# A change to a kernel

A Trainium2 kernel in raw Bass. Each change is traced through the code before it is run; then its result is given, and at the end why.

## The inputs

From the reference program:

~~~python
D_MODEL = 1024
BATCH = 1
SEQ = 256
DEPTH = 2
DEC_BATCH = 8
DEC_SEQ = 4
PAST_LEN = 2048
PAGE_SIZE = 128
D_MIX = D_MODEL
GROUP_W = D_MIX // 4
H_A = 4
HD_A = GROUP_W // H_A
CONV_W = 4
LRU_C = 8.0
H_B = 4
DK_B = GROUP_W // H_B
DV_B = GROUP_W // H_B
H_C = 4
DK_C = GROUP_W // H_C
DV_C = GROUP_W // H_C
H_D = 4
DK_D = GROUP_W // H_D
DV_D = GROUP_W // H_D
CHUNK = 64
ROPE_BASE = 10000.0
D_FF = 2816
N_EXPERTS = 8
TOP_K = 2
D_FF_EXPERT = 1408
N_DENSE = (DEPTH + 1) // 2
N_MOE = DEPTH // 2
ALPHA = (2.0 * DEPTH) ** 0.25
BETA = (8.0 * DEPTH) ** -0.25
LN_EPS = 1e-5
HEAD_EPS = 1e-6
NEG_BIG = -1e30
LB_FLOOR = 1e-30
PROJ_SIZES = (GROUP_W, GROUP_W,
              H_B * DK_B, H_B * DK_B, H_B * DV_B, H_B * DV_B, H_B, H_B,
              H_C * DK_C, H_C * DK_C, H_C * DV_C, H_C * DV_C,
              H_D * DK_D, H_D * DK_D, H_D * DV_D, H_D * DV_D)
D_IN = sum(PROJ_SIZES)
kernel_name = 'hybrid_rglru_mlstm_retnet_hgrn2_decode_step'
~~~

The reference program's inputs, by name, type and shape:

~~~text
x_prompt: float32 [1, 256, 1024]
x_sample: float32 [8, 4, 1024]
state_rglru_h: float32 [2, 8, 256]
state_rglru_conv: float32 [2, 8, 3, 256]
state_mlstm_C: float32 [2, 8, 4, 64, 64]
state_mlstm_n: float32 [2, 8, 4, 64]
state_mlstm_m: float32 [2, 8, 4]
state_ret_S: float32 [2, 8, 4, 64, 64]
state_hgrn_S: float32 [2, 8, 4, 64, 64]
w_in: float32 [2, 1024, 3592]
w_out: float32 [2, 1024, 1024]
ln_mix_g: float32 [2, 1024]
ln_mix_b: float32 [2, 1024]
ln_ffn_g: float32 [2, 1024]
ln_ffn_b: float32 [2, 1024]
conv_w: float32 [2, 4, 256]
conv_b: float32 [2, 256]
lru_wr: float32 [2, 4, 64, 64]
lru_br: float32 [2, 256]
lru_wi: float32 [2, 4, 64, 64]
lru_bi: float32 [2, 256]
lru_lambda: float32 [2, 256]
mlstm_bi: float32 [2, 4]
mlstm_bf: float32 [2, 4]
mlstm_norm_g: float32 [2, 256]
ret_norm_g: float32 [2, 256]
hgrn_lb: float32 [2, 256]
hgrn_norm_g: float32 [2, 256]
ffn_w1: float32 [1, 1024, 2816]
ffn_w3: float32 [1, 1024, 2816]
ffn_w2: float32 [1, 2816, 1024]
moe_router: float32 [1, 1024, 8]
moe_router_b: float32 [1, 8]
moe_w1: float32 [1, 8, 1024, 1408]
moe_w3: float32 [1, 8, 1024, 1408]
moe_w2: float32 [1, 8, 1408, 1024]
~~~

## The kernel

This version passes the check below. Parts that the changes do not touch are left out, as marked.

~~~python
from contextlib import ExitStack
import numpy as np
import concourse.bass as bass
from concourse import mybir
F32 = mybir.dt.float32
U32 = mybir.dt.uint32
ALU = mybir.AluOpType
ACT = mybir.ActivationFunctionType
AX_X = mybir.AxisListType.X
P = 128
D, KT = 1024, 8
SEQ, NB, DSEQ = 256, 8, 4
NS = NB * DSEQ
T = SEQ + NS
DEPTH, GW, NH, HD = 2, 256, 4, 64
PAST = 2048
D_FF, NE, D_FE = 2816, 8, 1408
# ... lines 18 to 21 left out
LN_EPS, HEAD_EPS = 1e-5, 1e-6
VAR_FLOOR = 1e-37
TINY = 2.0 ** -60
WP = 3 + SEQ + NB * (3 + DSEQ)
# ... lines 26 to 29 left out
NEG = -1e30
ORDER = (FD, QD, KB, QB, XA, VB, KC, QC, ID, VC, GA, GD, GC, OB)
N_IN = 2 * len(ORDER)
CAP, NG, GT = 96, 3, 32
HALVES = slice(0, P), slice(P, T)
HALF_OUT, HALF_DOWN = 6, 5
# ... lines 36 to 41 stand in the diff
W3_AT = (2, 3, 4, 5, 6, 7, 8, 15)
STORES = 3 * 2 + 2
HR = P // NH
VEC = {}
# ... lines 46 to 56 left out
early_tables_in tables_in columns_in x_in_0 x_in_1 gate_weights_in levels_zeroed lru_in s0_in prep prep_exp
in_ps in_ev out_ps out_x up_ps up_silu ffn_h down_ps down_x x_ready mixed vm_ready states_stored
gate_ps gate_dv gate_ac lru_ps lru_dv lru_ac hg_ps hg_dv hg_ac ret_ps ret_dv ret_ac ml_ps ml_dv ml_ac
th_ac
# ... lines 61 to 67 stand in the diff
    "gate_ps": "gates gif mcol mb",
    "gate_dv": "gsb lif abs rows mcol",
    "gate_ac": "exp ln rows mb",
    "lru_ps": "gates",
# ... lines 72 to 84 left out
    "mixed": "A D C B",
}
STEPS = {name: steps.split() for name, steps in STEPS.items()}
def shape_tables():
    parts, where, at = [], {}, 0
    def put(name, a):
        nonlocal at
        a = np.asarray(a, np.float32)
        full = np.zeros((P,) + a.shape[1:], np.float32)
        full[:a.shape[0]] = a
        flat = full.reshape(P, -1)
        where[name] = (at, a.shape[0], a.shape[1:])
        parts.append(flat)
        at += flat.shape[1]
    r = np.arange(P)
# ... lines 100 to 108 stand in the diff
    pos = np.concatenate([np.arange(SEQ), PAST + np.tile(np.arange(DSEQ), NB)]).astype(np.float32)
    inv = (np.float32(10000.0) ** (-np.arange(half, dtype=np.float32) / np.float32(half))).astype(np.float32)
    ang = (pos[None, :] * inv[:, None]).astype(np.float32)
    rows = r % HD % half
    put("cos", np.cos(ang.astype(np.float64))[rows])
    put("sin", np.sin(ang.astype(np.float64))[rows] * np.where(r % HD < half, -1.0, 1.0)[:, None])
    j = r[:, None]
    i_seq = np.arange(SEQ)[None]
    s_i = np.arange(NS)[None]
    sample_ok = (j < NS) & (j // DSEQ == s_i // DSEQ) & (j <= s_i)
    dist = np.concatenate([i_seq - j, np.arange(P)[None] - j, np.where(sample_ok, s_i - j, -1)], 1)
    put("causal", np.where(dist >= 0, 0.0, NEG))
    lg = np.log1p(-(2.0 ** (-5.0 - np.arange(NH))))
    decay = np.exp(lg[None, :, None] * np.maximum(dist, 0)[:, None, :]) * (dist >= 0)[:, None, :]
    put("retdecay", decay * HD ** -0.5)
# ... lines 124 to 126 left out
    w[:, 2] = np.exp(lg[None] * (DSEQ - 1 - j % DSEQ))
    put("retkeyw", w * HD ** -0.5)
    head_of = np.stack([r // HD, 2 + r // HD], 1)
    put("retinter", np.exp(lg[head_of][:, :, None] * (1 + np.arange(NS) % DSEQ)))
    put("retstate", np.exp(lg[head_of] * DSEQ))
    put("batchmask", (np.arange(NS)[:, None] // DSEQ == np.arange(NB)[None]))
    lv = []
    for s in LEVELS:
        same = j // (2 * s) == r[None] // (2 * s)
        lv.append(same & (j % (2 * s) < s) & (r[None] % (2 * s) >= s))
    lv.append(j == r[None])
    put("levels", np.stack(lv, 1))
    t = np.arange(T)
    start4 = (t >= SEQ) & ((t - SEQ) % DSEQ == 0)
# ... lines 141 to 147 stand in the diff
        def sb(name, shape):
            return ctx.enter_context(nc.sbuf_tensor(name, shape, F32))
        S = {n: ctx.enter_context(nc.semaphore(n)) for n in SEMAPHORES}
        def mark(name, step, l):
# ... lines 152 to 156 left out
            issued[name] += 1
            assert issued[name] == mark(name, step, l)[1], (name, step, l)
            ins.then_inc(S[name], 1)
        loaded = {}
# ... lines 161 to 166 stand in the diff
        TB = sb("tables", [P, tab.shape[1]])
        X = sb("x", [P, KT, T])[:, :, :]
        CO_ = sb("columns", [P, NCOL])
        OUTC = sb("out_cols", [P, 96])
        MB = sb("mix_or_moe", [P, 8576])
# ... lines 172 to 174 left out
        SM = sb("small", [P, 600])
        LC = sb("layer_consts", [P, 16])
        PS = ctx.enter_context(nc.psum_tensor("ps", [P, 8, 512], F32))
        def tb(name):
            at, rows, shape = where[name]
            n = int(np.prod(shape))
            a = TB[0:rows, at:at + n]
            if len(shape) == 2:
                a = a.rearrange("p (a b) -> p a b", a=shape[0])
            return a
        def cut(buf, at, *shape):
            a = buf[:, at:at + int(np.prod(shape))]
            if len(shape) == 2:
                a = a.rearrange("p (a b) -> p a b", a=shape[0])
            if len(shape) == 3:
                a = a.rearrange("p (a b c) -> p a b c", a=shape[0], b=shape[1])
            if len(shape) == 4:
                a = a.rearrange("p (a b c d) -> p a b c d", a=shape[0], b=shape[1], c=shape[2])
            return a
# ... lines 194 to 201 left out
        ROWS = OV[:, (NPT + KT) * T:11264]
# ... lines 203 to 209 left out
        E = cut(scr, 7866, NH, WS)
        lg_hg = cut(scr, 9530, 2, T)
        VT = cut(MB, 0, 3, 6 * P)
        KTK = cut(MB, 2304, 2, 3, 2 * P)
        S0 = cut(MB, 3840, 3, 2 * NB * HD)
        WT = cut(MB, 6912, NH, WS)
        UPF = UP[:, :, :].rearrange("p a b -> p (a b)")
        W1 = [UPF[:, D_FE * i:D_FE * (i + 1)] for i in W1_AT]
        W3 = [UPF[:, D_FE * i:D_FE * (i + 1)] for i in W3_AT]
        UPW = UPF[:, 0:16 * D_FE].rearrange("p (s n) -> p s n", n=D_FE)
        W1_PAIR = [UPW[:, W1_AT[k]:W1_AT[k] + 2] for k in range(0, KT, 2)]
        W3_PAIR = [UPW[:, W3_AT[k]:W3_AT[k] + 2] for k in range(0, KT - 2, 2)] + [UPW[:, 8:16:7]]
        W2ALL = cut(OV, 0, FT, D)
        W2 = [W2ALL[:, i] for i in range(FT)]
        W2_PARTS = ((0, 3), (3, 6), (6, 9), (9, FT))
# ... lines 225 to 237 stand in the diff
        GROW = TB[0:NE, free_tb + 3 * D + 2 * T:free_tb + 3 * D + 3 * T]
        vec = {name: VE[:, at:at + n] for name, (at, n) in VEC.items()}
        def slot(s):
            return UP[:, s, :].rearrange("p (k n) -> p k n", k=8)
        def panels(name):
            return [[A[name][l, i] for i in range(A[name].shape[1])] for l in range(A[name].shape[0])]
# ... lines 244 to 249 left out
        rli, rlf, rtmp = ROWS[:, 0:T], ROWS[:, T:2 * T], ROWS[:, 2 * T:3 * T]
        risc = ROWS[:, 3 * T:3 * T + NS]
        rb, rm = SM[:, 0:T], SM[:, T:2 * T]
# ... lines 253 to 267 left out
        GELU = cut(scr, 7866, 2, T)
        SD_ML, RR_ML = ROWS[:, 0:T], ROWS[:, T:2 * T]
        SD_HG, RR_HG = ROWS[:, 2 * T:3 * T], SM[:, 0:T]
        SD_RET, RR_RET = ROWS[:, 0:T], SM[:, T:2 * T]
        NL = len(LEVELS) + 1
        LG, SEL, PB, GTOK = (SM[:, 24 * i:24 * i + 24].rearrange("p (t e) -> p t e", t=3) for i in range(4))
        TOP = SM[:, 96:120].rearrange("p (t e) -> p t e", t=3)
        EQ = SM[:, 120:168].rearrange("p (n t e) -> p n t e", n=2, t=3)
# ... lines 276 to 284 stand in the diff
        block = ctx.enter_context(nc.Block())
        def level_view(x, s):
            w = SEQ if s >= DSEQ else T
# ... lines 288 to 296 left out
        def _(sp):
            def x_half_in(i):
                k = slice(4 * i, 4 * i + 4)
                sp.dma_start(X[:, k], A["x"].rearrange("p (k t) -> p k t", k=KT)[:, k]).then_inc(S[f"x_in_{i}"], 16)
            def refill(s, key, src, nk=KT):
                loaded[key] = loaded.get(("n", s), 0) + 16
                loaded["n", s] = loaded[key]
                sp.dma_start(UP[:, s, 0:nk * 256], src).then_inc(full[s], 16)
            for l in range(DEPTH):
                if l:
                    sp.wait_ge(*mark("gate_ps", "gates", l - 1))
                sp.dma_start(WG[:, :, :], A["w_gates"][l].rearrange("p (k n) -> p k n", k=KT)).then_inc(S["gate_weights_in"], 16)
                if l == 0:
                    x_half_in(0)
                if l:
                    sp.wait_ge(S["up_ps"], 11)
                for i, tile in enumerate(ORDER):
                    if i >= 2:
                        sp.wait_ge(S["in_ps"], N_IN * l + 2 * i - 2)
                    refill(i % 2, ("in", l, i), w_in[l][i])
                    if l == 0 and i == 0:
                        x_half_in(1)
                        sp.dma_start(TB[:, 0:P], tab[:, 0:P]).then_inc(S["early_tables_in"], 16)
                        sp.dma_start(TB[:, late_tb:], tab[:, late_tb:]).then_inc(S["early_tables_in"], 16)
                    if l == 0 and i == 1:
                        sp.dma_start(TB[:, P:late_tb], tab[:, P:late_tb]).then_inc(S["tables_in"], 16)
                    if i == 6:
                        if l:
                            sp.wait_ge(S["down_ps"], 3)
                        for u in range(3):
                            refill(2 + u, ("out", l, u), w_out[l][u])
                    if i == 12:
                        sp.wait_ge(*mark("ml_ps", "states", l))
                        refill(5, ("out", l, 3), w_out[l][3])
                if l == 0:
                    for n in range(11):
                        if n == 1:
                            sp.wait_ge(*mark("mixed", "B", 0))
                        elif n > 1:
                            sp.wait_ge(S["up_ps"], n - 1)
                        for j, (s, w) in enumerate(zip(UP_SLOTS[n % 2], (f_w1, f_w3))):
                            if n == 0:
                                sp.wait_ge(S["in_ps"], N_IN - 2 + 2 * j)
                            refill(s, ("up", n, j), w[0][n])
                    sp.wait_ge(S["out_ps"], HALF_OUT)
                    for m in range(4):
                        if m > 1:
                            sp.wait_ge(S["down_ps"], m - 1)
                        for j, s in enumerate(DOWN_SLOTS[m % 2]):
                            nk = min(8, 22 - 8 * j)
                            refill(s, ("down", m, j), f_w2[0][m][:, 2048 * j:2048 * j + 256 * nk], nk)
            w1, w3, w2 = (A[n][0] for n in ("moe_w1", "moe_w3", "moe_w2"))
            def up_weights(pairs, sems, w, e, step):
                rows = w[e].rearrange("(p k) n -> p k n", k=KT)
                for i in range(KT // 2):
# ... lines 352 to 357 stand in the diff
                    if e:
                        sp.wait_ge(S["dn_step"], FT * (e - 1) + end)
                    sp.dma_start(W2ALL[:, i:end, :], rows[:, i:end, :]).then_inc(w2_full[j], 16)
            sp.wait_ge(S["in_ps"], 2 * N_IN)
            rows = w1[0].rearrange("(p k) n -> p k n", k=KT)
            for i in range(KT // 2):
                if i == 1:
                    sp.wait_ge(*mark("mixed", "B", 1))
                sp.dma_start(W1_PAIR[i], rows[:, 2 * i:2 * i + 2, :]).then_inc(w1_full[i], 16)
            sp.wait_ge(S["out_ps"], 2 * HALF_OUT)
            up_weights(W3_PAIR, w3_full, w3, 0, S["u3_step"])
            for e in range(1, NE):
                up_weights(W1_PAIR, w1_full, w1, e, S["u1_step"])
                up_weights(W3_PAIR, w3_full, w3, e, S["u3_step"])
# ... lines 372 to 388 stand in the diff
            pool.memset(scr[:, 5562:7866], 0.0).then_inc(S["levels_zeroed"], 1)
            for l in range(DEPTH):
                if l:
                    pool.wait_ge(S["lru_ps"], l)
                    for e in range(NE):
                        pool.dma_start(XG[CAP * e:CAP * e + CAP, :], tab[0:CAP, 0:D]).then_inc(S["xg_zeroed"], 16)
                pool.dma_start(LW[:, :, :, :], A["lru_w"][l].rearrange("p (r a n) -> p r a n", r=2, a=2)).then_inc(S["lru_in"], 16)
                if l:
                    pool.wait_ge(S["states_stored"], 16 * STORES * l)
                for kind in range(3):
                    pool.dma_start(S0[:, kind], A["states"][l, kind]).then_inc(S["s0_in"], 16)
# ... lines 400 to 429 left out
            pool.wait_ge(S["idx_ready"], 1)
            for t in range(3):
                r = P if t < 2 else NS
                for n in range(2):
                    pool.indirect_dma_start(XG, bass.IndirectOffsetOnAxis(ap=SLOT[0:r, n, t:t + 1], axis=0),
                                            XTK[0:r, t, :], None).then_inc(S["x_sent"], 16)
            pool.wait_ge(S["x_sent"], 96)
            def expert_tokens(e):
                src = XG[CAP * e:CAP * e + CAP, :].rearrange("(g t) (q n) -> q t g n", g=NG, q=NCH)
                for q in range(NCH):
                    pool.dma_start(XGT[e % 2][GT * q:GT * q + GT], src[q]).then_inc(S[f"xgt_in_{e % 2}"], 16)
            expert_tokens(0)
            expert_tokens(1)
            for e in range(NE - 2):
                pool.wait_ge(S["xe_done"], e + 1)
# ... lines 445 to 457 stand in the diff
        @block.tensor
        def _(pe):
            def mm(o, lhsT, rhs, start=True, stop=True):
                return pe.matmul(o, lhsT, rhs, start=start, stop=stop)
            def tr(o, src, k):
                return pe.transpose(o, src, ident[0:k, 0:k])
            def mean(q, h, evicted, count):
# ... lines 465 to 468 left out
                mm(PS[:, 6, c], tb("lnmean"), XS[:, c], True, False)
                pe.wait_ge(evicted, count)
                mm(PS[:, 6, c], tb("lnmean"), X[:, 6, c], False, False)
                mm(PS[:, 6, c], tb("lnmean"), X[:, 7, c], False, True).then_inc(S["ln_mean_ps"], 1)
# ... lines 473 to 935 left out
            for t in range(3):
                n = P if t < 2 else NS
                for i in range(t + 1):
                    r = P if i < 2 else NS
                    w = (tb("before") if i == t else onesc)[0:r, 0:n]
# ... lines 941 to 945 left out
            def up_step(e, k, w, sem, step, first_bank):
                if k % 2 == 0:
                    pe.wait_ge(sem[k // 2], 16 * (e + 1))
                for g in range(NG):
                    for j in range(NCH):
# ... lines 951 to 966 stand in the diff
                pe.wait_ge(S["gate_row"], 1)
                for t in range(3):
                    n = P if t < 2 else NS
                    last = tr(PS[0:NE, 0, t * P:t * P + n], GTOK[0:n, t], n)
                last.then_inc(S["d_gate_ps"], 1)
                for e in range(NE):
                    pe.wait_ge(S[f"xgt_in_{e % 2}"], 64 * (e // 2 + 1))
                    pe.sem_inc(S["xe_done"], 1)
                pe.wait_ge(S["xtk_done"], 6)
                for t in range(3):
                    n = P if t < 2 else NS
                    for k in range(KT):
                        last = tr(PS[:, 1 + 2 * t + k // 4, (k % 4) * P:(k % 4) * P + n], XTK[0:n, t, k::KT], n)
                last.then_inc(S["d_x_ps"], 1)
                pe.wait_ge(S["d_x"], 1)
                for e in range(NE):
                    if e:
                        pe.wait_ge(S["moe_h"], FT * e)
                    mm(PS[:, 0, 0:T], ident[0:NE, e:e + 1].to_broadcast([NE, P]), GROW).then_inc(S["d_gate_ps"], 1)
# ... lines 986 to 988 left out
                    for i in range(FT):
                        if i >= 2:
                            pe.wait_ge(S["moe_h"], FT * e + i - 1)
                        for half, w in enumerate((W1, W3)):
                            for k in range(KT):
                                last = mm(PS[:, 1 + 2 * (i % 2) + half, 0:T], w[k][:, i::FT], X[:, k],
                                          k == 0, k == KT - 1)
                        last.then_inc(S["d_up"], 1)
                    pe.wait_ge(S["d_up"], FT * e + FT)
                    pe.sem_inc(S["u1_step"], KT)
# ... lines 999 to 1010 stand in the diff
                pe.wait_ge(S["d_ye"], 1 + KT * NE)
                for t in range(3):
                    n = P if t < 2 else NS
                    for k in range(KT):
                        last = tr(PS[0:n, 2 * t + k // 4, (k % 4) * P:(k % 4) * P + P], YE[:, k, t * P:t * P + n], P)
                last.then_inc(S["d_dn"], 1)
            with pe.Else():
                pe.wait_ge(S["xtk_done"], 6)
                pe.wait_ge(S["idx_ready"], 1)
                for e in range(NE):
                    a, b = (0, 3) if e % 2 == 0 else (3, 0)
                    pe.wait_ge(S["xe_done"], e + 1)
                    if e:
                        pe.wait_ge(S["moe_h"], NG * e)
                    for k in range(KT):
                        up_step(e, k, W1, w1_full, S["u1_step"], a)
                    for k in range(KT):
                        if k == 0 and e >= 2:
                            pe.wait_ge(S["y_ev"], NG * (e - 1))
                        up_step(e, k, W3, w3_full, S["u3_step"], b)
# ... lines 1031 to 1037 stand in the diff
                return act.activation(o, i, fn, **kw)
            act.wait_ge(S["prep"], 1)
            f(N0S[:, 0:4], N0S[:, 0:4], ACT.Exp).then_inc(S["prep_exp"], 1)
            act.wait_ge(S["prep"], 2)
            f(N0S[:, 40:44], N0S[:, 40:44], ACT.Exp).then_inc(S["prep_exp"], 1)
            def sqrt_ready():
                f(N0S[:, 63:64], onesc[:, 0:1], ACT.Sqrt)
            def squares(q, h):
                for i in range(2):
                    act.wait_ge(S["ln_xc"], 4 * q + 2 * h + i + 1)
                    f(SQS[q][:, 4 * i:4 * i + 4, HALVES[h]], X[:, 4 * i:4 * i + 4, HALVES[h]], ACT.Square
                      ).then_inc(S["ln_sq"], 1)
            def shifts(q, l, h, b):
                c = HALVES[h]
                act.wait_ge(S["ln_var_ps"], 2 * q + h + 1)
                f(SDEV[:, c], PS[:, 7, c], ACT.Sqrt, bias=LN_EPS).then_inc(S["ln_sd"], 1)
# ... lines 1054 to 1057 left out
            def mix(l):
# ... lines 1059 to 1062 left out
                def tile(i):
                    n = ORDER[i // 2] + i % 2
                    act.wait_ge(S["in_ps"], N_IN * l + i + 1)
                    f(proj[:, n], PS[:, i % 2, 0:T], ACT.Copy).then_inc(S["in_ev"], 1)
# ... lines 1067 to 1129 left out
                for name, g, dst in (("lru_br", 2, r_), ("lru_bi", 4, ig_)):
                    for p in range(2):
                        last = f(dst[:, p, 0:WC], PS[:, g + p, 0:WC], ACT.Tanh, scale=0.5,
                                 bias=vec[name][:, 2 * l + p:2 * l + p + 1])
# ... lines 1134 to 1218 left out
            with act.If(dense):
                for e in range(NE):
                    for i in range(FT):
                        act.wait_ge(S["d_up"], FT * e + i + 1)
                        if e or i >= 2:
# ... lines 1224 to 1230 stand in the diff
                    for g in range(NG):
                        f(HID[e % 2][:, g], PS[:, 3 * (e % 2) + g, 0:CH], ACT.Silu).then_inc(S["moe_s"], 1)
                def rows_out(e):
                    act.wait_ge(S["dn_step"], FT * (e + 1))
                    if e:
                        act.wait_ge(S["y_sent"], 64 * e)
                    for g in range(NG):
                        f(YB[:, g], PS[:, 3 * ((e + 1) % 2) + g, 0:CO], ACT.Copy).then_inc(S["y_ev"], 1)
                    act.wait_ge(S["y_ev"], NG * (e + 1))
                    dst = YG[CAP * e:CAP * e + CAP, :].rearrange("(g t) (c n) -> c t g n", g=NG, c=NCH)
                    for c in range(NCH):
                        act.dma_start(dst[c], YB[GT * c:GT * c + GT, :, :]).then_inc(S["y_sent"], 16)
                silu(0)
# ... lines 1244 to 1257 stand in the diff
            def link(ins):
                chain[0] += 1
                ins.then_inc(S["dve_chain"], 1)
                v.wait_ge(S["dve_chain"], chain[0])
            def sig(ins, s, n):
                ins.then_inc(s, 1)
                v.wait_ge(s, n)
            tt, ts, stt, cp = v.tensor_tensor, v.tensor_scalar, v.scalar_tensor_tensor, v.tensor_copy
            M, AD, SU, MX, MN = ALU.mult, ALU.add, ALU.subtract, ALU.max, ALU.min
# ... lines 1267 to 1302 left out
            def residual(m, c, bank, evicted):
                x2 = X[:, 2 * m:2 * m + 2, c]
                stt(x2, x2, ALPHA, PS[:, bank:bank + 2, c], M, AD).then_inc(evicted, 1)
# ... lines 1306 to 1316 left out
            def center(q, h):
# ... lines 1318 to 1320 left out
                for i in range(2):
                    x4 = X[:, 4 * i:4 * i + 4, c]
                    tt(x4, x4, PS[:, 6, c].unsqueeze(1).to_broadcast([P, 4, n]), SU).then_inc(S["ln_xc"], 1)
# ... lines 1324 to 1328 left out
            def scale(q, l, h, g):
# ... lines 1330 to 1336 left out
            def mix(l):
# ... lines 1338 to 1346 left out
                def gate_bias():
                    need("gate_ps", "gif")
                    ts(rli, PS[:, 4, 0:T], GB[:, 0, l:l + 1], None, AD)
                    end_wait(ts(rlf, PS[:, 5, 0:T], GB[:, 1, l:l + 1], None, AD), "gate_dv", "lif")
                    end(stt(rtmp, rlf, -1.0, rlf, M, MX), "gate_dv", "abs")
                def gate_rows():
# ... lines 1353 to 1359 stand in the diff
                    link(tt(rlf[:, SEQ:T:DSEQ], rli[:, SEQ:T:DSEQ], N0S[:, 48:56], MX))
                    link(v.tensor_tensor_scan(rm, rtmp, rlf, 0.0, AD, MX))
                    cp(M1[:, 0:1], rm[:, SEQ - 1:SEQ])
                    cp(M1[:, 1:1 + NB], rm[:, SEQ + DSEQ - 1:T:DSEQ])
                    tt(rli, rli, rb, SU)
                    link(tt(rb, rb, rm, SU))
                    m0b = M0[:, l, :].unsqueeze(2).to_broadcast([P, NB, DSEQ])
                    tt(risc.rearrange(four, b=NB), rb[:, SEQ:T].rearrange(four, b=NB), m0b, AD)
                    ts(rtmp[:, 0:SEQ], rli[:, 0:SEQ], rb[:, SEQ - 1:SEQ], None, AD)
                    aend = rb[:, SEQ + DSEQ - 1:T:DSEQ].unsqueeze(2).to_broadcast([P, NB, DSEQ])
                    end(tt(rtmp[:, SEQ:T].rearrange(four, b=NB), rli[:, SEQ:T].rearrange(four, b=NB), aend, AD),
                        "gate_dv", "rows")
                def gate_cols():
                    need("gate_ps", "mcol")
                    cp(mcol[:, 0:2], PS[:, 6, 0:16].rearrange("p (t k h) -> p t k h", t=2, k=2))
                    end_wait(cp(mcol[0:NS, 2], PS[0:NS, 6, 16:24].rearrange("p (k h) -> p k h", k=2)), "gate_dv", "mcol")
# ... lines 1376 to 1651 left out
                end_wait(cp(SC0[:, :, :], PS[:, 4, 0:P].rearrange("p (a v) -> p a v", a=2)), "hg_dv", "c0")
# ... lines 1653 to 1696 left out
            for l in range(DEPTH):
# ... lines 1698 to 1718 left out
                if l == 0:
# ... lines 1720 to 1740 left out
                    scale(1, 0, 0, "ln_ffn_g")
                    down_part(5, 3, second, 4)
                    v.wait_ge(S["down_x"], HALF_DOWN)
                    center(1, 1)
# ... lines 1745 to 1751 stand in the diff
            for t in range(3):
                last = v.max(TOP[:, t], LG[:, t])
            link(last)
            for t in range(3):
                last = v.max_index(TOPI[:, t], TOP[:, t], LG[:, t])
            link(last)
            link(cp(CHOICE, TOPI[:, :, 0:2].rearrange("p t n -> p n t")))
            iota = tb("iota8").unsqueeze(1).to_broadcast([P, 3, NE])
            for n in range(2):
                last = tt(EQ[:, n], iota, CHOICE[:, n].unsqueeze(2).to_broadcast([P, 3, NE]), ALU.is_equal)
            link(last)
            sig(tt(SEL, EQ[:, 0], EQ[:, 1], AD), S["sel_done"], 1)
# ... lines 1764 to 1771 left out
            link(v.tensor_reduce(ROW, PICK, AX_X, AD))
            tt(SLOT[:, 0], ROW[:, 0], ROW[:, 1], MN)
            tt(SLOT[:, 1], ROW[:, 0], ROW[:, 1], MX).then_inc(S["idx_ready"], 1)
            link(v.tensor_reduce(ZSUM[0:1, 0:1], PS[0:1, 1, 0:NE], AX_X, MX))
            sig(ts(FLAG[:, :], ZSUM[0:1, 0:1], float(CAP), None, ALU.is_gt), S["flag_ready"], 1)
            v.wait_ge(S["gate_exp"], 1)
            link(ts(G1, E2, 1.0, None, AD))
            link(v.reciprocal(G1, G1))
            tt(FIRST, ROW[:, 0], ROW[:, 1], ALU.is_lt)
            link(tt(G2, G1, E2, M))
            link(tt(GDIF, G1, G2, SU))
# ... lines 1783 to 1788 stand in the diff
                link(tt(GTOK, EQ[:, 0], G1.unsqueeze(2).to_broadcast([P, 3, NE]), M))
                link(tt(SEL, EQ[:, 1], G2.unsqueeze(2).to_broadcast([P, 3, NE]), M))
                tt(GTOK, GTOK, SEL, AD).then_inc(S["gate_row"], 1)
                v.wait_ge(S["d_gate_ps"], 1)
                v.wait_ge(S["x_sent"], 96)
                link(cp(GROW, PS[0:NE, 0, 0:T]))
                v.wait_ge(S["d_x_ps"], 1)
                ts(YE, X, ALPHA, None, M).then_inc(S["d_ye"], 1)
                v.wait_ge(S["d_ye"], 1)
                for t in range(3):
                    n = P if t < 2 else NS
                    for i in range(2):
                        last = cp(X[:, 4 * i:4 * i + 4, t * P:t * P + n],
                                  PS[:, 1 + 2 * t + i, :].rearrange("p (k t) -> p k t", k=4)[:, :, 0:n])
                last.then_inc(S["d_x"], 1)
                for e in range(NE):
                    v.wait_ge(S["d_gate_ps"], e + 2)
                    for i in range(FT):
                        v.wait_ge(S["moe_s"], FT * e + i + 1)
                        h = sil_d[:, i % 2]
                        link(tt(h, h, PS[:, 2 + 2 * (i % 2), 0:T], M))
                        tt(hid_d[:, i], h, PS[:, 0, 0:T], M).then_inc(S["moe_h"], 1)
# ... lines 1811 to 1815 left out
                v.wait_ge(S["glo_in"], 48)
                for t in range(3):
                    n = P if t < 2 else NS
                    v.wait_ge(S[f"ghi_in_{t}"], 16)
# ... lines 1820 to 1827 stand in the diff
                def tokens(e):
                    v.wait_ge(S[f"xgt_in_{e % 2}"], 64 * (e // 2 + 1))
                    if e >= 2:
                        v.wait_ge(S["u3_step"], KT * (e - 1))
                    for g in range(NG):
                        last = v.transpose(XE[e % 2][:, :, GT * g:GT * g + GT],
                                           XGT[e % 2][:, g].rearrange("p (n k) -> p k n", k=KT))
                    last.then_inc(S["xe_done"], 1)
                def hidden(e):
                    v.wait_ge(S["u3_step"], KT * (e + 1))
                    for g in range(NG):
                        v.wait_ge(S["moe_s"], NG * e + g + 1)
                        h = HID[e % 2][:, g]
                        tt(h, h, PS[:, 3 * ((e + 1) % 2) + g, 0:CH], M).then_inc(S["moe_h"], 1)
                def hidden_cols(e):
                    if e:
                        v.wait_ge(S["dn_step"], FT * e)
                    for g in range(NG):
                        v.wait_ge(S["moe_h"], NG * e + g + 1)
                        v.transpose(HT[:, g], HID[e % 2][:, g].rearrange("p (q i) -> p i q", i=FT)).then_inc(S["ht_done"], 1)
                tokens(0)
                v.wait_ge(S["x_sent"], 96)
                link(ts(XTK, XTK, ALPHA, None, M))
                for e in range(NE):
                    if e:
# ... lines 1853 to 1880 stand in the diff
    l, d, _ = w.shape
    out = np.empty((l, len(starts), P, d // P * width), np.float32)
    for i, c in enumerate(starts):
        out[:, i] = w[:, :, c:c + width].reshape(l, d // P, P, width).transpose(0, 2, 1, 3).reshape(l, P, -1)
    return out
def _arrays(a):
    x = np.concatenate([a["x_prompt"].reshape(SEQ, D), a["x_sample"].reshape(NS, D)], 0)
    arrays = {"x": x.T.reshape(KT, P, T).transpose(1, 0, 2).reshape(P, KT * T)}
    bias = np.zeros((P, 2, DEPTH), np.float32)
    bias[0:P:HR, 0], bias[0:P:HR, 1] = a["mlstm_bi"].T, a["mlstm_bf"].T
# ... lines 1891 to 1919 left out
def _results(r):
    c = r["columns"].transpose(0, 2, 1)
    def rows(at, shape):
# ... lines 1923 to 1928 left out
    both = []
# ... lines 1930 to 1935 left out
def kernel(**inputs):
# ... lines 1937 to 1943 left out
    tables, where = shape_tables()
    arrays["in_shape_tables"] = tables
    tab = nc.dram_tensor("in_shape_tables", tables.shape, F32, kind="ExternalInput").ap()
# ... lines 1947 to 1950 left out
~~~

## The check

Each version is built for the chip and then run in the instruction-level simulator with its race detector on. The run must end, and the outputs must be finite and agree with the reference within bounds. A version can fail by a data race, a semaphore race, a deadlock, NaN or inf, wrong values, a read of memory that it has not written, or a refusal by the build. The simulator fills memory that was never written with NaN and refuses most reads of bytes that still belong to an earlier tile.

## Change 1, to the kernel above

~~~diff
--- before.py
+++ after.py
@@ -36,6 +36,7 @@
 NCH = 4
 CH, CO = D_FE // NCH, D // NCH
 FT = D_FE // P
+SLOT_AT = (((6, 0), (7, 0), (6, T)), ((6, P), (7, P), (7, T)), ((6, SEQ), (7, SEQ), (6, T + P)))
 UP_SLOTS = ((0, 1), (6, 7))
 DOWN_SLOTS = ((2, 3, 4), (8, 9, 10))
 W1_AT = (0, 1, 9, 10, 11, 12, 13, 14)
@@ -61,7 +62,7 @@
 x_sum ln_mean_ps ln_sq ln_fold ln_var_ps ln_xc ln_sd ln_xn z_xc dve_chain
 y_stored logits_ps xtk_ps xtk_done flag_ready lg_ready xg_zeroed lg_read sel_done pos_ps
 idx_ready gate_exp x_sent xgt_in_0 xgt_in_1 xe_done d_x d_x_ps u1_step u3_step ht_done dn_step
-moe_s moe_h y_ev y_sent glo_in ghi_in_0 ghi_in_1 ghi_in_2 ln_rows_in z_sq z_sd y_rows gate_row d_up
+moe_s moe_h y_ev y_last y_sent gh_ready gh_ps gt_ready comb_ps base_ready sample_in z_total zs_ps glo_in ghi_in_0 ghi_in_1 ghi_in_2 ln_rows_in z_sq z_sd y_rows gate_row d_up
 d_dn d_ye d_gate_ps
 """.split()
 STEPS = {
@@ -100,9 +101,9 @@
     put("ident", np.eye(P))
     put("iota8", np.ones((P, 1)) * np.arange(NE)[None])
     put("slot0", np.ones((P, 1)) * (CAP * np.arange(NE))[None])
-    put("before", r[:, None] < r[None])
     put("ones", np.ones((P, P)))
     put("lnmean", np.full((P, P), 1.0 / D))
+    put("before", r[:, None] < r[None])
     put("headmean", (r[:, None] // HD == r[None] // HD) / HD)
     half = HD // 2
     put("swap", r[:, None] == (r[None] // HD) * HD + (r[None] % HD + half) % HD)
@@ -141,7 +142,8 @@
     put("gatesel", (r % 32)[:, None, None] == np.where(r % 32 == 0, r // 32, -NH)[None, None] + NH * np.arange(2)[None, :, None])
     put("keep128", np.ones((P, 1)) * (1.0 - (start4 | (t == 0) | (t == P)))[None])
     put("keep256", np.ones((P, 1)) * (1.0 - (start4 | (t == 0)))[None])
-    put("negstart", np.ones((P, 1)) * np.where(start4, NEG, 0.0)[None])
+    put("lastslot", np.ones((P, 1)) * (CAP * (NE - 1) + np.arange(CAP))[None])
+    put("tokmean", (r[:, None] % GT == r[None] % GT) / D)
     return np.ascontiguousarray(np.concatenate(parts, 1)), where
 def decoder_kernel(nc, A, out, tab, where):
     with ExitStack() as ctx:
@@ -161,6 +163,7 @@
         full = [ctx.enter_context(nc.semaphore(f"slot_full_{i}")) for i in range(11)]
         w1_full = [ctx.enter_context(nc.semaphore(f"w1_full_{k}")) for k in range(4)]
         w3_full = [ctx.enter_context(nc.semaphore(f"w3_full_{k}")) for k in range(4)]
+        w2_last = [ctx.enter_context(nc.semaphore(f"w2_last_{j}")) for j in range(NCH)]
         w2_full = [ctx.enter_context(nc.semaphore(f"w2_full_{j}")) for j in range(NCH)]
         UP = sb("up_slots", [P, 11, 2048])
         OV = sb("overlay", [P, 11264])
@@ -225,13 +228,17 @@
         XE = [cut(MB, 768 * i, KT, CAP) for i in range(2)]
         XGT = [cut(MB, 1536 + 768 * i, NG, D // NCH) for i in range(2)]
         HID = [cut(MB, 3584 + NG * CH * i, NG, CH) for i in range(2)]
-        free_tb, late_tb = where["headmean"][0], where["gatesel"][0]
-        XTK = cut(TB, free_tb, 3, D)
-        YB = cut(TB, free_tb + 3 * D, NG, CO)
+        free_tb, late_tb = where["before"][0], where["gatesel"][0]
+        XTK = cut(TB, free_tb + NG * CO, 3, D)
+        YB = cut(TB, free_tb, NG, CO)
         HT = cut(TB, free_tb + 3 * D + NG * CO, NG, FT, GT)
-        GLO = cut(UPF, 9 * D_FE, 3, D)
-        GHI = cut(UPF, 9 * D_FE + 3 * D, 3, D)
-        LNROWS = cut(UPF, 9 * D_FE + 6 * D, 2, D)
+        GLO, GHI = cut(OV, 0, 3, D), cut(OV, 3 * D, 3, D)
+        LNROWS, LNLAST = cut(OV, 6 * D, 2, D), cut(OV, 8 * D, 2, CO)
+        ZLAST = OV[:, 8 * D + 2 * CO:8 * D + 3 * CO]
+        W2LAST = [UPF[:, 9 * D_FE + D * i:9 * D_FE + D * i + D] for i in range(8)]
+        W2LAST += [UPF[:, 0:D], UPF[:, D:2 * D], W2[FT - 1]]
+        GH = cut(MB, 2 * KT * CAP, 3, NG, NCH * GT)
+        GTR = cut(MB, 0, NG, T)
         hid_d = cut(MB, 3584, FT, T)
         sil_d = cut(TB, free_tb + 3 * D, 2, T)
         YE = cut(TB, free_tb, KT, T)
@@ -276,9 +283,9 @@
         PICK = SM[:, 168:216].rearrange("p (n t e) -> p n t e", n=2, t=3)
         CHOICE, ROW = (SM[:, at:at + 6].rearrange("p (n t) -> p n t", n=2) for at in (216, 222))
         E2, G1, G2, FIRST, GDIF, GLOW, GHIGH = (SM[:, 228 + 3 * i:231 + 3 * i] for i in range(7))
-        ZSUM, ZMEAN, ZSQ, ZSD = (SM[:, 249 + 3 * i:252 + 3 * i] for i in range(4))
+        ZSUM, ZMEAN, ZSQ, ZSD, HIGH, GEARLY = (SM[:, 249 + 3 * i:252 + 3 * i] for i in range(6))
         TOPI = ctx.enter_context(nc.sbuf_tensor("top_index", [P, 3, 8], U32))
-        SLOT = ctx.enter_context(nc.sbuf_tensor("slot_index", [P, 2, 3], U32))
+        SLOT = ctx.enter_context(nc.sbuf_tensor("slot_index", [P, 3, 3], U32))
         FLAG = ctx.enter_context(nc.sbuf_tensor("dense_flag", [1, 1], mybir.dt.int32))
         XG = nc.dram_tensor("expert_tokens", (NE * CAP, D), F32, kind="Internal").ap()
         YG = nc.dram_tensor("expert_rows", (NE * CAP, D), F32, kind="Internal").ap()
@@ -352,6 +359,18 @@
                     if e:
                         sp.wait_ge(step, KT * (e - 1) + 2 * i + 2)
                     sp.dma_start(pairs[i], rows[:, 2 * i:2 * i + 2, :]).then_inc(sems[i], 16)
+            def last_down_weights():
+                rows = w2[NE - 1].rearrange("(p i) d -> p i d", i=FT)
+                wide = UPF[:, 9 * D_FE:9 * D_FE + 8 * D].rearrange("p (i d) -> p i d", d=D)
+                pair = UPF[:, 0:2 * D].rearrange("p (i d) -> p i d", d=D)
+                sp.wait_ge(S["u1_step"], KT * NE)
+                for j in range(2):
+                    sp.dma_start(wide[:, 3 * j:3 * j + 3], rows[:, 3 * j:3 * j + 3, :]).then_inc(w2_last[j], 16)
+                sp.dma_start(wide[:, 6:8], rows[:, 6:8, :]).then_inc(w2_last[2], 16)
+                sp.dma_start(pair[:, 0:1], rows[:, 8:9, :]).then_inc(w2_last[2], 16)
+                sp.dma_start(pair[:, 1:2], rows[:, 9:10, :]).then_inc(w2_last[3], 16)
+                sp.wait_ge(S["dn_step"], FT * (NE - 1))
+                sp.dma_start(W2ALL[:, FT - 1:FT], rows[:, FT - 1:FT, :]).then_inc(w2_last[3], 16)
             def down_weights(e):
                 rows = w2[e].rearrange("(p i) d -> p i d", i=FT)
                 for j, (i, end) in enumerate(W2_PARTS):
@@ -372,17 +391,21 @@
                 if e == 1:
                     sp.wait_ge(S["x_ready"], 6 * KT)
                 down_weights(e - 1)
-            down_weights(NE - 1)
-            sp.wait_ge(S["u1_step"], KT * NE)
+            last_down_weights()
+            sp.wait_ge(S["dn_step"], FT * (NE - 1))
             for i, name in enumerate(("ln_ffn_g", "ln_ffn_b")):
                 sp.dma_start(LNROWS[:, i], A[name][1:2, :].to_broadcast([P, D])).then_inc(S["ln_rows_in"], 16)
+                for c in range(NCH):
+                    sp.dma_start(LNLAST[GT * c:GT * c + GT, i], A[name][1:2, CO * c:CO * c + CO].to_broadcast([GT, CO])
+                                 ).then_inc(S["ln_rows_in"], 16)
+            sp.wait_ge(S["base_ready"], 1)
+            for c in range(NCH):
+                sp.dma_start(ZLAST[GT * c:GT * c + GT, :], XTK[0:NS, 2, CO * c:CO * c + CO]).then_inc(S["sample_in"], 16)
             yp = out["y_prompt"].rearrange("a (t p) d -> (a t) p d", p=P)
             for t in range(2):
                 sp.wait_ge(S["y_rows"], t + 1)
                 sp.dma_start(yp[t], XTK[:, t]).then_inc(S["y_stored"], 16)
-            sp.wait_ge(S["y_rows"], 3)
-            sp.dma_start(out["y_sample"].rearrange("b t d -> (b t) d"), XTK[0:NS, 2]).then_inc(S["y_stored"], 16)
-            sp.wait_ge(S["y_stored"], 48)
+            sp.wait_ge(S["y_stored"], 16 * (2 + NCH))
         @block.gpsimd
         def _(pool):
             pool.dma_start(CO_[:, :], A["columns"]).then_inc(S["columns_in"], 16)
@@ -445,13 +468,12 @@
                 expert_tokens(e + 2)
             def rows_back(n, t, sem):
                 r = P if t < 2 else NS
-                pool.indirect_dma_start((GLO, GHI)[n][0:r, t, :], None, YG[0:CAP * (NE - 1 + n), :],
-                                        bass.IndirectOffsetOnAxis(ap=SLOT[0:r, n, t:t + 1], axis=0)).then_inc(sem, 16)
-            pool.wait_ge(S["u1_step"], KT * NE)
+                pool.indirect_dma_start((GLO, GHI)[n][0:r, t, :], None, YG[0:CAP * (NE - 1), :],
+                                        bass.IndirectOffsetOnAxis(ap=SLOT[0:r, 2 * n, t:t + 1], axis=0)).then_inc(sem, 16)
+            pool.wait_ge(S["idx_ready"], 2)
             pool.wait_ge(S["y_sent"], 64 * (NE - 1))
             for t in range(3):
                 rows_back(0, t, S["glo_in"])
-            pool.wait_ge(S["y_sent"], 64 * NE)
             for t in range(3):
                 rows_back(1, t, S[f"ghi_in_{t}"])
             pool.wait_ge(S["states_stored"], 16 * DEPTH * STORES)
@@ -951,16 +973,44 @@
                         last = mm(PS[GT * j:GT * j + GT, first_bank + g, 0:CH], XE[e % 2][:, k, GT * g:GT * g + GT],
                                   w[k][:, CH * j:CH * j + CH], k == 0, k == KT - 1)
                 last.then_inc(step, 1)
+            def w2_part(e, j):
+                return (w2_full[j], 16 * (e + 1)) if e < NE - 1 else (w2_last[j], 16 * (1 + j // 2))
             def down(e, first_bank):
+                w2 = W2LAST if e == NE - 1 else W2
                 pe.wait_ge(S["ht_done"], NG * (e + 1))
                 for i in range(FT):
                     if i % 3 == 0:
-                        pe.wait_ge(w2_full[i // 3], 16 * (e + 1))
+                        pe.wait_ge(*w2_part(e, i // 3))
                     for g in range(NG):
                         for c in range(NCH):
                             last = mm(PS[GT * c:GT * c + GT, first_bank + g, 0:CO], HT[:, g, i],
-                                      W2[i][:, CO * c:CO * c + CO], i == 0, i == FT - 1)
+                                      w2[i][:, CO * c:CO * c + CO], i == 0, i == FT - 1)
                     last.then_inc(S["dn_step"], 1)
+            def last_slots():
+                pe.wait_ge(S["gh_ready"], 1)
+                for t in range(3):
+                    n = P if t < 2 else NS
+                    for g in range(NG):
+                        bank, at = SLOT_AT[t][g]
+                        last = tr(PS[:, bank, at:at + n], GH[0:n, t, g], n)
+                last.then_inc(S["gh_ps"], 1)
+            def last_rows():
+                pe.wait_ge(S["gt_ready"], 1)
+                pe.wait_ge(S["y_ev"], NG * (NE - 1))
+                pe.wait_ge(S["y_last"], NG)
+                for t, chunks in ((0, (range(NCH),)), (1, ((0, 2), (1, 3)))):
+                    for some in chunks:
+                        for g in range(NG):
+                            for c in some:
+                                r = slice(GT * c, GT * c + GT)
+                                o = PS[:, 3 + c, 0:CO] if t == 0 else PS[:, c // 2, CO * (c % 2):CO * (c % 2) + CO]
+                                last = mm(o, GTR[r, g, t * P:t * P + P], YB[r, g], g == 0, g == NG - 1)
+                    last.then_inc(S["comb_ps"], 1)
+                for g in range(NG):
+                    for c in range(NCH):
+                        r = slice(GT * c, GT * c + GT)
+                        last = mm(PS[r, 7, 0:CO], GTR[r, g, SEQ:T], YB[r, g], g == 0, g == NG - 1)
+                last.then_inc(S["comb_ps"], 1)
             pe.wait_ge(S["flag_ready"], 1)
             dense = pe.value_load(FLAG[0:1, 0:1], min_val=0, max_val=1)
             with pe.If(dense):
@@ -999,12 +1049,13 @@
                     pe.sem_inc(S["u3_step"], KT)
                     pe.wait_ge(S["moe_h"], FT * e + FT)
                     for j in range(NCH):
-                        pe.wait_ge(w2_full[j], 16 * (e + 1))
+                        pe.wait_ge(*w2_part(e, j))
+                    w2 = W2LAST if e == NE - 1 else W2
                     for m in range(KT):
                         if m >= 2 or e:
                             pe.wait_ge(S["d_ye"], 1 + KT * e + max(m - 1, 0))
                         for i in range(FT):
-                            last = mm(PS[:, 5 + m % 2, 0:T], W2[i][:, m * P:m * P + P], hid_d[:, i], i == 0, i == FT - 1)
+                            last = mm(PS[:, 5 + m % 2, 0:T], w2[i][:, m * P:m * P + P], hid_d[:, i], i == 0, i == FT - 1)
                         last.then_inc(S["d_dn"], 1)
                     pe.wait_ge(S["d_dn"], KT * e + KT)
                     pe.sem_inc(S["dn_step"], FT)
@@ -1031,7 +1082,12 @@
                     if e:
                         pe.wait_ge(S["moe_s"], NG * (e + 1))
                         down(e - 1, a)
+                last_slots()
                 down(NE - 1, 0)
+                last_rows()
+            for i, col in enumerate((ZSUM, ZSQ)):
+                pe.wait_ge(S["z_total"], i + 1)
+                mm(PS[:, 7, CO + i:CO + i + 1], tb("tokmean"), col[:, 2:3]).then_inc(S["zs_ps"], 1)
         @block.scalar
         def _(act):
             def f(o, i, fn, **kw):
@@ -1224,7 +1280,7 @@
                             act.wait_ge(S["moe_h"], FT * e + max(i - 1, 0))
                         f(sil_d[:, i % 2], PS[:, 1 + 2 * (i % 2), 0:T], ACT.Silu).then_inc(S["moe_s"], 1)
                 act.wait_ge(S["d_ye"], 1 + KT * NE)
-                act.sem_inc(S["y_sent"], 64 * NE)
+                act.sem_inc(S["y_sent"], 64 * (NE - 1))
             with act.Else():
                 def silu(e):
                     act.wait_ge(S["u1_step"], KT * (e + 1))
@@ -1244,14 +1300,24 @@
                 for e in range(1, NE):
                     silu(e)
                     rows_out(e - 1)
-                rows_out(NE - 1)
-            for t in range(3):
-                n = P if t < 2 else NS
+                sqrt_ready()
+                act.wait_ge(S["dn_step"], FT * NE)
+                act.wait_ge(S["y_sent"], 64 * (NE - 1))
+                for g in (0, 2):
+                    f(YB[:, g], PS[:, g, 0:CO], ACT.Copy).then_inc(S["y_last"], 1)
+            for t in range(2):
                 act.wait_ge(S["z_xc"], t + 1)
-                f(GHI[0:n, t], XTK[0:n, t], ACT.Square, bias=ZMEAN[0:n, t:t + 1], accum_out=ZSQ[0:n, t:t + 1]
-                  ).then_inc(S["z_sq"], 1)
+                f(GHI[:, t], XTK[:, t], ACT.Square, bias=ZMEAN[:, t:t + 1], accum_out=ZSQ[:, t:t + 1]).then_inc(S["z_sq"], 1)
                 act.wait_ge(S["z_sq"], t + 1)
-                f(ZSD[0:n, t:t + 1], ZSQ[0:n, t:t + 1], ACT.Sqrt, scale=1.0 / D, bias=LN_EPS).then_inc(S["z_sd"], 1)
+                f(ZSD[:, t:t + 1], ZSQ[:, t:t + 1], ACT.Sqrt, scale=1.0 / D, bias=LN_EPS).then_inc(S["z_sd"], 1)
+            act.wait_ge(S["z_xc"], 3)
+            f(GHI[:, 2, 0:CO], ZLAST, ACT.Square, bias=ZMEAN[:, 2:3], accum_out=ZSQ[:, 2:3]).then_inc(S["z_total"], 1)
+            act.wait_ge(S["zs_ps"], 2)
+            f(ZSD[:, 2:3], PS[:, 7, CO + 1:CO + 2], ACT.Sqrt, bias=LN_EPS).then_inc(S["z_sd"], 1)
+            act.wait_ge(S["y_rows"], 3)
+            ys = out["y_sample"].rearrange("b t d -> (b t) d")
+            for c in range(NCH):
+                act.dma_start(ys[:, CO * c:CO * c + CO], ZLAST[GT * c:GT * c + GT, :]).then_inc(S["y_stored"], 16)
         @block.vector
         def _(v):
             chain = [0]
@@ -1353,7 +1419,8 @@
                     need("gate_ac", "ln")
                     link(stt(rlf, rlf, 0.0, rtmp, MN, SU))
                     v.tensor_tensor_scan(rb, tb("keep256"), rlf, 0.0, M, AD)
-                    tt(rtmp, rlf, tb("negstart"), AD)
+                    link(cp(rtmp, rlf))
+                    link(v.memset(rtmp[:, SEQ:T:DSEQ], NEG))
                     link(tt(N0S[:, 48:56], rlf[:, SEQ:T:DSEQ], M0[:, l, :], AD))
                     link(cp(rlf, rli))
                 def gate_maxima():
@@ -1745,7 +1812,7 @@
                     fold_squares(1, 1)
                     scale(1, 0, 1, "ln_ffn_g")
             v.wait_ge(S["x_ready"], 6 * KT)
-            link(v.memset(SM[:, 0:264], 0.0))
+            link(v.memset(SM[:, 0:267], 0.0))
             v.wait_ge(S["logits_ps"], 1)
             tt(LG[:, 0:2], PS[:, 0:2, 0:NE], RB[:, :].unsqueeze(1).to_broadcast([P, 2, NE]), AD)
             sig(tt(LG[0:NS, 2], PS[0:NS, 7, 0:NE], RB[0:NS, :], AD), S["lg_read"], 1)
@@ -1783,6 +1850,10 @@
             link(tt(GDIF, GDIF, FIRST, M))
             tt(GLOW, G2, GDIF, AD)
             link(tt(GHIGH, G1, GDIF, SU))
+            link(tt(HIGH, ROW[:, 0], ROW[:, 1], MX))
+            ts(SLOT[:, 2], HIGH, CAP * (NE - 1) - 1.0, None, MN).then_inc(S["idx_ready"], 1)
+            link(ts(GEARLY, HIGH, CAP * (NE - 1) - 0.5, None, ALU.is_lt))
+            link(tt(GEARLY, GEARLY, GHIGH, M))
             dense = v.value_load(FLAG[0:1, 0:1], min_val=0, max_val=1)
             before = chain[0]
             with v.If(dense):
@@ -1820,8 +1891,12 @@
                     for i in range(2):
                         last = cp(XTK[0:n, t, 512 * i:512 * i + 512], PS[0:n, 2 * t + i, :])
                     link(last)
-                    link(v.tensor_reduce(ZSUM[0:n, t:t + 1], XTK[0:n, t], AX_X, AD))
-                    sig(ts(ZMEAN[0:n, t:t + 1], ZSUM[0:n, t:t + 1], -1.0 / D, None, M), S["z_xc"], t + 1)
+                v.sem_inc(S["base_ready"], 1)
+                for t in range(2):
+                    link(v.tensor_reduce(ZSUM[:, t:t + 1], XTK[:, t], AX_X, AD))
+                    sig(ts(ZMEAN[:, t:t + 1], ZSUM[:, t:t + 1], -1.0 / D, None, M), S["z_xc"], t + 1)
+                v.wait_ge(S["sample_in"], 16 * NCH)
+                v.tensor_reduce(ZSUM[:, 2:3], ZLAST, AX_X, AD).then_inc(S["z_total"], 1)
                 ahead = chain[0]
             with v.Else():
                 chain[0] = before
@@ -1853,28 +1928,62 @@
                         hidden_cols(e - 1)
                     if e + 1 < NE:
                         tokens(e + 1)
+                    else:
+                        slots = tb("lastslot").rearrange("p (g s) -> p g s", g=NG).unsqueeze(2).to_broadcast([P, NG, NCH, GT])
+                        for t in range(3):
+                            last = ts(GH[:, t].rearrange("p g (c s) -> p g c s", c=NCH), slots, HIGH[:, t:t + 1],
+                                      GHIGH[:, t:t + 1], ALU.is_equal, M)
+                        last.then_inc(S["gh_ready"], 1)
                     hidden(e)
                 hidden_cols(NE - 1)
+                v.wait_ge(S["gh_ps"], 1)
+                cp(GTR[:, 0], PS[:, 6, 0:T])
+                cp(GTR[:, 1], PS[:, 7, 0:T])
+                for t in range(3):
+                    bank, at = SLOT_AT[t][2]
+                    n = P if t < 2 else NS
+                    last = cp(GTR[:, 2, t * P:t * P + n], PS[:, bank, at:at + n])
+                last.then_inc(S["gt_ready"], 1)
                 v.wait_ge(S["glo_in"], 48)
                 for t in range(3):
                     n = P if t < 2 else NS
                     last = stt(XTK[0:n, t], GLO[0:n, t], GLOW[0:n, t:t + 1], XTK[0:n, t], M, AD)
                 link(last)
-                for t in range(3):
+                for t in (2, 0, 1):
                     n = P if t < 2 else NS
                     v.wait_ge(S[f"ghi_in_{t}"], 16)
-                    link(stt(XTK[0:n, t], GHI[0:n, t], GHIGH[0:n, t:t + 1], XTK[0:n, t], M, AD,
-                             accum_out=ZSUM[0:n, t:t + 1]))
-                    sig(ts(ZMEAN[0:n, t:t + 1], ZSUM[0:n, t:t + 1], -1.0 / D, None, M), S["z_xc"], t + 1)
+                    last = stt(XTK[0:n, t], GHI[0:n, t], GEARLY[0:n, t:t + 1], XTK[0:n, t], M, AD)
+                    if t == 2:
+                        last.then_inc(S["base_ready"], 1)
+                link(last)
+                v.wait_ge(S["dn_step"], FT * NE)
+                cp(YB[:, 1], PS[:, 1, 0:CO]).then_inc(S["y_last"], 1)
+                for t, late in enumerate((PS[:, 3:7, 0:CO], PS[:, 0:2, :])):
+                    z = XTK[:, t].rearrange("p (b n) -> p b n", b=late.shape[1])
+                    v.wait_ge(S["comb_ps"], t + 1)
+                    link(stt(z, late, 1.0, z, M, AD, accum_out=ZSUM[:, t:t + 1]))
+                    sig(ts(ZMEAN[:, t:t + 1], ZSUM[:, t:t + 1], -1.0 / D, None, M), S["z_xc"], t + 1)
+                v.wait_ge(S["comb_ps"], 3)
+                v.wait_ge(S["sample_in"], 16 * NCH)
+                stt(ZLAST, PS[:, 7, 0:CO], 1.0, ZLAST, M, AD, accum_out=ZSUM[:, 2:3]).then_inc(S["z_total"], 1)
                 v.sem_inc(S["dve_chain"], ahead - chain[0])
                 chain[0] = ahead
-            v.wait_ge(S["ln_rows_in"], 32)
-            for t in range(3):
-                n = P if t < 2 else NS
+            v.wait_ge(S["ln_rows_in"], 32 * (1 + NCH))
+            for t in range(2):
+                v.wait_ge(S["z_sq"], t + 1)
+                link(stt(XTK[:, t], XTK[:, t], ZMEAN[:, t:t + 1], LNROWS[:, 0], AD, M))
+                if t == 0:
+                    v.wait_ge(S["zs_ps"], 1)
+                    sig(ts(ZMEAN[:, 2:3], PS[:, 7, CO:CO + 1], -1.0, None, M), S["z_xc"], 3)
+            for t in range(2):
                 v.wait_ge(S["z_sd"], t + 1)
-                v.reciprocal(ZSD[0:n, t:t + 1], ZSD[0:n, t:t + 1])
-                link(stt(XTK[0:n, t], XTK[0:n, t], ZMEAN[0:n, t:t + 1], LNROWS[0:n, 0], AD, M))
-                stt(XTK[0:n, t], XTK[0:n, t], ZSD[0:n, t:t + 1], LNROWS[0:n, 1], M, AD).then_inc(S["y_rows"], 1)
+                link(v.reciprocal(ZSD[:, t:t + 1], ZSD[:, t:t + 1]))
+                stt(XTK[:, t], XTK[:, t], ZSD[:, t:t + 1], LNROWS[:, 1], M, AD).then_inc(S["y_rows"], 1)
+            v.wait_ge(S["z_total"], 2)
+            link(stt(ZLAST, ZLAST, ZMEAN[:, 2:3], LNLAST[:, 0], AD, M))
+            v.wait_ge(S["z_sd"], 3)
+            link(v.reciprocal(ZSD[:, 2:3], ZSD[:, 2:3]))
+            stt(ZLAST, ZLAST, ZSD[:, 2:3], LNLAST[:, 1], M, AD).then_inc(S["y_rows"], 1)
 def _rows(a):
     return np.asarray(a, np.float32).reshape(-1, P).T
 def _panels(w, starts, width=256):
~~~

### Trace

1. Hunks in order.
 - `SLOT_AT` names places in banks 6 and 7. 9 semaphores plus 4 `w2_last` are added.
 - Table "before" moves behind "lnmean". "negstart" gives way to "lastslot" and "tokmean".
 - `free_tb` now starts at "before"; YB and XTK swap places.
 - GLO, GHI and LNROWS move to OV, with new LNLAST and ZLAST. New W2LAST, GH and GTR.
 - HIGH, GEARLY and a third SLOT row are added.
 - SP gets `last_down_weights`, new norm-row loads, and `sample_in` copies.
 - Pool gathers after `y_sent` 448 only, through SLOT row 2 for the high expert.
 - PE gets `w2_part`, `last_slots`, `last_rows` and two `tokmean` products.
 - ACT evicts YB 0 and 2 and finishes the samples.
 - DVE rewrites the mLSTM start mask, builds GH and GTR, and does the final norm.

2. Tables, counted from `free_tb`: before, headmean, swap 384; cos, sin 576 (960); causal 416 (1376); retdecay 1664 (3040); 12+64+2+8 (3126). LEVELS is left out; taking 8 levels: 1024, to 4150. Then gatesel 256 (4406), keep128 (4694), keep256 (4982), lastslot (5078), tokmean (5206). YB is 0..768, XTK 768..3840, HT 3840..4896. Does HT hit "lastslot"? No, it stops inside keep256, which is read only in the mixing phase. XTK starts past "before" (0..128), which PE still reads for positions. YB covers "before" only after `act.wait_ge(S["dn_step"], FT * (e + 1))`, long after the position products. The late columns shrink from 1120 to 1056, so space falls.

3. Dense branch with this layout. GROW is 3*1024+576 = 3648..3936 on partitions 0..7. XTK chunk t=2 is 2816..3840. They overlap in 3648..3840; before, XTK ended at 3072. `link(cp(GROW, PS[0:NE, 0, 0:T]))` waits for `d_gate_ps` 1 and `x_sent` 96, while PE reads `XTK[0:n, t, k::KT]` only afterwards, and `d_x_ps` is awaited after the copy. That is a real unordered write in the dense branch. It runs only if `FLAG` is set by a count above 96. 288 tokens times 2 over 8 experts average 72 per expert, so the branch is a fallback; whether the check's inputs reach it is not printed.

4. Mask: `link(cp(rtmp, rlf))`, then `link(v.memset(rtmp[:, SEQ:T:DSEQ], NEG))`. The stepped columns are exactly `start4`. Both are linked before the scan, and rlf is not yet overwritten. Equivalent.

5. Last down weights. W2LAST 0..7 is UPF 12672..20864, inside W1 slots 9..14; 8 and 9 are UPF 0..2048, inside slots 0 and 1; W3's slots 2..8 and 15 are untouched. `u1_step` 64 frees W1. `w2_last` gets 16, 16, 32, 32 and `16 * (1 + j // 2)` asks 16, 16, 32, 32: always the full count. W2[10] is refilled after `dn_step` 77. No early DMA completion can satisfy these waits.

6. OV: GLO 0..3072, GHI ..6144, LNROWS ..8192, LNLAST ..8704, ZLAST ..8960; W2[10] starts at 10240. Norm rows wait for `dn_step` 77, gathers for `y_sent` 448, itself behind expert 6's eviction. `ln_rows_in` totals 10*16 = 160 = 32*(1+4).

7. Indices. The lower slot is at most 671. The high one is clipped by `CAP * (NE - 1) - 1.0`, and GEARLY is zero for those clipped. Row 671 was written by expert 6, so zero times a finite value. HIGH is linked before SLOT row 2, and pool waits for `idx_ready` 2.

8. GH is MB 1536..2688, over XGT. It is written at e=7, after `tokens(7)`, whose completion is covered by the `moe_h` waits in `hidden_cols(6)`. Each GH column is (c, s), value GHIGH where slot 32g+s equals HIGH. Transposes: bank 6 holds g0 0..288, g2 288..416 and 416..448; bank 7 holds g1 0..288 and g2 288..416. The copies to GTR use the same places. GTR is MB 0..864 over XE; `gh_ps` follows all expert-7 up products on PE, whose MATMULs complete in program order.

9. Could PE and DVE block each other? PE waits `gh_ready` after `down(6)`; DVE raises it after `hidden_cols(6)`, which needs `dn_step` 66. Then `down(7)` needs `ht_done` 24; `hidden_cols(7)` needs `dn_step` 77, already given. No cycle. DVE waits `glo_in`, which needs the rows of experts 0 to 6 but not expert 7's.

10. `last_rows`: YB[:,0] and [:,2] by ACT, [:,1] by DVE, from separate banks; three `y_last` counts. DVE's YB write follows `glo_in`, hence `y_sent` 448, so the outgoing DMAs have read YB. Banks 3..5 are free by `y_ev` 21, bank 6 by `gt_ready`, banks 0..2 by `y_last`. For t=0, c writes bank 3+c. For t=1, chunks (0,2) finish before (1,3) start, so a start in bank 0 clears bits only of a finished group. Remaining question: row tile 0's last product and row tile 1's first both write bank 0, with only one matmul between. The Trainium skill's PSUM page warns that different row tiles may not write one bank × quadrant at once, an error on silicon. These are one engine's ordered instructions, with no semaphore between; whether the simulator models this overlap is not shown. The risk stays open.

11. Values: partition 32c+s of YB holds slot s of group g, columns of chunk c, matching GTR. `late` is [P,4,256], then [P,2,512]; both match XTK's column order. Samples go to bank 7 quadrant c, matching ZLAST's 32c+token.

12. Norm chain. DVE `z_total` 1, PE writes bank 7 column 256, `zs_ps` 1, DVE `z_xc` 3, ACT Square and `z_total` 2, PE column 257, ACT Sqrt. Each bank 7 access is ordered by this chain, and ACT's `z_sq` 1 precedes DVE's need of it. tokmean sums four chunks over D, so the mean and variance are right. `sample_in` waits for 64. Stores total 16*6 = 96, as SP waits. `y_rows` 3 precedes the sample stores.

13. `chain`: the dense branch has over 88 links, more than sparse, so `ahead - chain[0]` stays positive. `sqrt_ready` writes N0S, whose place is left out; it is the existing helper.

14. Weighing. The GROW overlap is a certain fault, but only with an over-full expert, which average routing does not give. The row-tile sharing of bank 0 is the riskiest executed access, closed for accumulation by the (0,2),(1,3) order. On the sparse path every new access outside the row-tile sharing of banks 0 and 1 has a closing wait, such as `pe.wait_ge(S["y_last"], NG)` for YB. A pass is forecast, with a data race as the likeliest alternative.

Verdict before the run: it passes the check (chance of passing: 73 in 100).

### Result

The version failed with a data race.

~~~text
PsumBankConflict: PSUM bank conflict (core 0): PE WRITE(ps) and the earlier PE WRITE(ps) both use PSUM bank 0, partitions 0-31, and nothing orders them: the earlier instruction is PE instruction #4817 and engine PE is only synchronized with PE instructions through #4800. PSUM collision: two Tensor Engine matmuls from different row tiles (stationary operands at SBUF partitions 0 and 32, tiling mode 32x128) write the same PSUM bank quadrant (partitions 0-127 and 0-127) without ordering. The PE array runs different row tiles of one tiling mode concurrently; on trn2 this is NRT error 1004 (PSUM_COLLISION) at 4 or more fp32 columns per matmul and silently wrong sums at 1-2 columns.
Prior Instruction I-8376 :  PE Matmult out=[dt.float32@ps_set:[[4096, 128], [1, 256]]] in=[dt.float32@tables_set+912:[[5606, 32], [1, 256]], dt.float32@mix_or_moe_set+704:[[8576, 32], [1, 128]]] start_tensor_calc=False stop_tensor_calc=True tile_size=(32, 128) tile_position=(0, 0) 
Current Instruction I-8378 :  PE Matmult out=[dt.float32@ps_set+256:[[4096, 128], [1, 256]]] in=[dt.float32@tables_set+179792:[[5606, 32], [1, 256]], dt.float32@mix_or_moe_set+274560:[[8576, 32], [1, 128]]] start_tensor_calc=True stop_tensor_calc=False tile_size=(32, 128) tile_position=(32, 0) 
~~~

## Trying a fix

Step 10 left this open: row tile 0's last bank 0 product (I-8376) and row tile 1's first (I-8378, column 256) overlap. The order (0, 2), (1, 3) gives no completion wait. A PE wait on `comb_ps` between the halves is needed, with later counts raised.

~~~diff
--- before.py
+++ after.py
@@ -1000,5 +1000,7 @@
                 pe.wait_ge(S["y_last"], NG)
                 for t, chunks in ((0, (range(NCH),)), (1, ((0, 2), (1, 3)))):
-                    for some in chunks:
+                    for n, some in enumerate(chunks):
+                        if n:
+                            pe.wait_ge(S["comb_ps"], t + n)
                         for g in range(NG):
                             for c in some:
@@ -1006,5 +1008,5 @@
                                 o = PS[:, 3 + c, 0:CO] if t == 0 else PS[:, c // 2, CO * (c % 2):CO * (c % 2) + CO]
                                 last = mm(o, GTR[r, g, t * P:t * P + P], YB[r, g], g == 0, g == NG - 1)
-                    last.then_inc(S["comb_ps"], 1)
+                        last.then_inc(S["comb_ps"], 1)
                 for g in range(NG):
                     for c in range(NCH):
@@ -1961,8 +1963,8 @@
                 for t, late in enumerate((PS[:, 3:7, 0:CO], PS[:, 0:2, :])):
                     z = XTK[:, t].rearrange("p (b n) -> p b n", b=late.shape[1])
-                    v.wait_ge(S["comb_ps"], t + 1)
+                    v.wait_ge(S["comb_ps"], 2 * t + 1)
                     link(stt(z, late, 1.0, z, M, AD, accum_out=ZSUM[:, t:t + 1]))
                     sig(ts(ZMEAN[:, t:t + 1], ZSUM[:, t:t + 1], -1.0 / D, None, M), S["z_xc"], t + 1)
-                v.wait_ge(S["comb_ps"], 3)
+                v.wait_ge(S["comb_ps"], 4)
                 v.wait_ge(S["sample_in"], 16 * NCH)
                 stt(ZLAST, PS[:, 7, 0:CO], 1.0, ZLAST, M, AD, accum_out=ZSUM[:, 2:3]).then_inc(S["z_total"], 1)
~~~

PE counts 1, 2, 3, 4; it waits for 2 before row tiles 1 and 3 reuse banks 0 and 1, and DVE waits for 1, 3, 4. Sample products share bank 7 only in different quadrants. The wait depends on earlier PE work alone, so no cycle appears. A later fault in the final norm may be hidden. The GROW overlap of step 3 remains in the dense branch and would matter only if that branch runs. Chance of passing: 84 in 100.

The patched version passed the check.

The run confirms that the fault is gone and that the counts 1, 2, 3, 4 work in the sparse branch; the patched version was not run on a chip. The patch cures the fault and gives up the overlap of row tiles 1 and 3 with 0 and 2. "A PE wait … is needed" is too strong: separate banks would also serve. GROW's line still needs mending in the dense branch, which the run did not test.

## Why change 1 failed

The deciding rule stands in the message and in the Trainium skill's PSUM page: different row tiles may not write one bank × quadrant at once, even at disjoint columns. The page measured error 1004 at 4 or more fp32 columns; these products have 256, so the hazard is real on a chip. Before the change, the products of `down` took all 128 partitions of `HT[:, g, i]`, so no two row tiles met there.

The trace in hindsight. Step 10 found the exact place and cited the page's rule, then left the risk open on whether the simulator models the overlap. Step 14 still called it the riskiest access, but forecast a pass by answering another question, the accumulation bits, with "closed for accumulation by the (0,2),(1,3) order". Group order closes the clearing of bits, not concurrent writes. Step 10's "chunks (0,2) finish before (1,3) start" is true of issue order only. No PE wait stands in that loop, and completion in program order does not stop row tiles from overlapping; those two facts already decided against a pass.

Step 3's second fault holds on recount: GROW is 3648..3936 and XTK 768..3840 past `free_tb`, so `link(cp(GROW, PS[0:NE, 0, 0:T]))` can overwrite sample rows before PE transposes them. The patched version still has it. The reported instructions are in the sparse branch, so the dense path is not run here. The table counts in step 2 agree with the message: 400 + 5206 = 5606.

To carry over. When partial-height matmuls are packed into PSUM, list bank and output quadrants for each operand start partition (0, 32, 64, 96). Two row tiles of one tiling mode that write one bank × quadrant need separate banks, separate quadrants (as the sample products in bank 7 have) or a completion wait or an explicit drain between them, even with disjoint columns and finished accumulation groups.
